# A change to a kernel

A Trainium2 kernel in raw Bass. Each change is traced through the code before it is run; then its result is given, and at the end why.

## The inputs

From the reference program:

~~~python
D_MODEL = 2048
BATCH = 1
SEQ = 256
DEPTH = 2
CHUNK = 64
GDN_HEADS = 8
GDN_HEAD_DIM = 128
GDN_WIDTH = GDN_HEADS * GDN_HEAD_DIM
GDN_CONV = 4
CONV_WIDTH = 1024
CONV_KERNEL = 31
ATT_HEADS = 8
ATT_KV_HEADS = 2
ATT_HEAD_DIM = 128
ATT_WIDTH = ATT_HEADS * ATT_HEAD_DIM
ATT_KV_WIDTH = ATT_KV_HEADS * ATT_HEAD_DIM
IDX_HEADS = 8
IDX_HEAD_DIM = 64
TOPK_MAX = 256
QBLOCK = 128
REL_BUCKETS = 32
REL_MAX_DIST = 128
N_BRANCH = 3
EPS = 1e-6
IN_SPLITS = (3 * GDN_WIDTH, GDN_WIDTH, GDN_HEADS, GDN_HEADS, 2 * CONV_WIDTH, CONV_WIDTH,
             ATT_WIDTH, ATT_KV_WIDTH, ATT_KV_WIDTH, ATT_WIDTH, IDX_HEADS * IDX_HEAD_DIM,
             IDX_HEAD_DIM, IDX_HEADS, N_BRANCH * D_MODEL)
N_IN = sum(IN_SPLITS)
kernel_name = 'hybrid_gdn_conformer_dsa_trunk'
_drawn_inputs = setup_inputs
def setup_inputs(seed: int = 0) -> dict:
    key = jax.random.key(seed)
    ks = jax.random.split(key, 24)
    d = D_MODEL
    def nrm(k, shape, scale):
        return jax.random.normal(k, shape, jnp.float32) * scale
    return {
        'x': nrm(ks[0], (BATCH, SEQ, d), 1.0),
        'c': nrm(ks[1], (BATCH, d), 1.0),
        'rel_bias': nrm(ks[2], (REL_BUCKETS, ATT_HEADS), 0.5),
        'w_ada': nrm(ks[3], (DEPTH, d, 3 * d), 0.5 * d ** -0.5),
        'b_ada': nrm(ks[4], (DEPTH, 3 * d), 0.02),
        'norm_g': 1.0 + nrm(ks[5], (DEPTH, d), 0.02),
        'w_in': nrm(ks[6], (DEPTH, d, N_IN), d ** -0.5),
        'b_gate': nrm(ks[7], (DEPTH, N_BRANCH * d), 0.02),
        'conv_a_w': nrm(ks[8], (DEPTH, GDN_CONV, 3 * GDN_WIDTH), GDN_CONV ** -0.5),
        'a_log': jnp.log(jax.random.uniform(ks[9], (DEPTH, GDN_HEADS), jnp.float32, 1.0, 16.0)),
        'dt_bias': -4.0 + nrm(ks[10], (DEPTH, GDN_HEADS), 0.5),
        'gdn_norm_g': 1.0 + nrm(ks[11], (DEPTH, GDN_HEAD_DIM), 0.02),
        'w_proj_a': nrm(ks[12], (DEPTH, GDN_WIDTH, d), GDN_WIDTH ** -0.5),
        'conv_b_w': nrm(ks[13], (DEPTH, CONV_KERNEL, CONV_WIDTH), CONV_KERNEL ** -0.5),
        'conv_b_b': nrm(ks[14], (DEPTH, CONV_WIDTH), 0.02),
        'ln_b_g': 1.0 + nrm(ks[15], (DEPTH, CONV_WIDTH), 0.02),
        'ln_b_b': nrm(ks[16], (DEPTH, CONV_WIDTH), 0.02),
        'w_proj_b': nrm(ks[17], (DEPTH, CONV_WIDTH, d), CONV_WIDTH ** -0.5),
        'q_norm_g': 1.0 + nrm(ks[18], (DEPTH, ATT_HEAD_DIM), 0.02),
        'k_norm_g': 1.0 + nrm(ks[19], (DEPTH, ATT_HEAD_DIM), 0.02),
        'w_proj_c': nrm(ks[20], (DEPTH, ATT_WIDTH, d), ATT_WIDTH ** -0.5),
        'w_out': nrm(ks[21], (DEPTH, d, d), d ** -0.5),
    }
def setup_inputs(seed=0):
    import zlib
    import numpy as np
    out = dict(_drawn_inputs(seed))
    spreads = {}
    factors = {'rel_bias': 4.21,
     'b_ada': 3.475,
     'norm_g': 7.317,
     'b_gate': 8.0,
     'gdn_norm_g': 8.0,
     'conv_b_b': 8.0,
     'ln_b_g': 8.0,
     'ln_b_b': 8.0,
     'q_norm_g': 8.0,
     'k_norm_g': 8.0}
    for name, (base, spread) in spreads.items():
        noise = np.random.default_rng([zlib.crc32(name.encode()), seed]).standard_normal(out[name].shape)
        drawn = base * np.exp(spread * noise) if base else spread * noise
        out[name] = jnp.asarray(drawn.astype(out[name].dtype))
    for name, factor in factors.items():
        out[name] = (out[name] * factor).astype(out[name].dtype)
    return out
~~~

## The kernel

This version passes the check below. Parts that the changes do not touch are left out, as marked.

~~~python
from contextlib import ExitStack
import math
import numpy as np
import concourse.bass as bass
from concourse import mybir
F32 = mybir.dt.float32
F32R = mybir.dt.float32r
ALU = mybir.AluOpType
ACT = mybir.ActivationFunctionType
AX = mybir.AxisListType
P = 128
D = 2048
T = 256
DEPTH = 2
KT = D // P
HEADS = 8
# ... lines 17 to 20 left out
TAPS_B = 31
CW = 1024
CT = CW // P
# ... lines 24 to 26 left out
BUCKETS = 32
# ... lines 28 to 30 left out
COL = {}
# ... lines 32 to 35 left out
    COL[_n] = _at
    _at += _s
N_IN = _at
MISC = IDIM + 3 * HEADS
MH = IDIM
HK = 2
GW = 512
HC = P * HK * GW
RING = 4
G_IN = KT // HK
G_PR = CT // HK
GROUPS = 2 + 1 + 1 + 4 + 6 + 2 + 2 + 2 + 12 + 12 + 4
HCL = 36 * G_IN + 12 * G_PR
# ... lines 49 to 67 left out
    def put(name, v, at=0):
# ... lines 69 to 94 left out
def trunk(nc, xt, cvec, rel_bias, w_ada, w_in, w_pa, w_pb, w_pc, w_out, params, consts, hot, out):
    ctx = ExitStack()
    with ctx:
        base = 16512
        def sb(name, kb, shape, dt=F32, off=0):
            return nc.alloc_sbuf_tensor_at(name, [P] + list(shape), dt, offset=base + int(kb * 1024) + off)
        raw = sb("raw", 0, [RING, HK, GW])
        wh = sb("wh", 16, [RING, HK, GW], F32R)
        wl = sb("wl", 32, [RING, HK, GW], F32R)
        ah = sb("ah", 48, [KT, T], F32R)
# ... lines 105 to 114 left out
        cond = tiny("cond", [KT])
        craw = tiny("craw", [KT])
        mods = tiny("mods", [2 * KT])
        gout = tiny("gout", [KT])
        gsc = tiny("gsc", [KT])
        hbg = tiny("hbg", [3 * KT])
# ... lines 121 to 134 left out
        rbt = tiny("rbt", [HEADS])
# ... lines 136 to 138 left out
        merged = sb("merged", 98, [KT, T])
# ... lines 140 to 145 left out
        pad = TAPS_B - 1
        upad = sb("upad", 170, [CT, pad + T])
# ... lines 148 to 164 left out
        glt = sb("glt", 162, [4, T])
# ... lines 166 to 184 left out
        state = sb("state", 187, [HEADS, P])
        vnew = [sb("vnew0", 191, [HEADS, P]), sb("vnew1", 94, [HEADS, P])]
        osq = sb("osq", 138, [CT, T])
        ors = sb("ors", 154, [CT, T])
# ... lines 189 to 195 stand in the diff
        hotsb = sb("hotsb", 114, [2 * T])
        rbb = sb("rbb", 116, [P])
        stage = sb("stage", 118, [2, 2 * T])
        ps = nc.alloc_psum_tensor("ps", [P, 8, 512], F32)
        pb = [ps[:, 4 + n, :] for n in range(4)]
        skew = nc.dram_tensor("skew", (HEADS, P, 2 * T), F32, kind="Internal").ap()
        x1 = nc.dram_tensor("x1", (P, KT * T), F32, kind="Internal").ap()
        sems = {}
        def sem(name):
            if name not in sems:
                sems[name] = ctx.enter_context(nc.semaphore(name))
            return sems[name]
        def c_(name, at=0, n=None):
            o, s = CON[name]
            return con[:, o + at:o + at + (n or s)]
        ident, ones = c_("ident"), c_("ones")
        def p_(layer, name, at=0, n=None):
            o, s = PAR[name]
            return par[:, layer, o + at:o + at + (n or s)]
        def spread(ap, at, shape):
            return ap.unsqueeze(at).broadcast_to(shape)
        raw_landed = [sem(f"raw_landed{n}") for n in range(RING)]
        gemm_free = [sem("gemm_free0"), sem("gemm_free1")]
# ... lines 219 to 224 stand in the diff
        GATE = {"a": 0, "b": 1, "c": 2}
        SHIFT, SCALE, GATING = 0, 1, 2
        TURN = G_IN + G_PR
        UNIT_A, UNIT_W = 4, 3
        SCALE_SIDE = UNIT_A + 3 * UNIT_W - 1
        def mod_units(layer):
            first = layer * 3 * KT
            return first, first + KT, first + 2 * KT
        def turn_units(layer, br, last):
            if br == "b":
                part = (layer, GATING, UNIT_A) if not last else (layer + 1, SHIFT, 0)
            elif br == "a":
                part = (layer + 1, SHIFT, UNIT_A) if not last else (layer + 1, SCALE, 0)
# ... lines 238 to 249 left out
        def _(sp):
            sp.dma_start(craw[:], cvec).then_inc(sem("c_landed"), 16)
            sp.dma_start(con[:], consts).then_inc(sem("con_landed"), 16)
            sp.dma_start(hotsb[0:BUCKETS, :], hot).then_inc(sem("hot_landed"), 16)
# ... lines 254 to 266 stand in the diff
                    sp.wait_ge(sem("x_done"), 4 * layer + j + 1)
                    sp.dma_start(dst.rearrange("p (k t) -> p k t", t=T)[:, 4 * j:4 * j + 4], xs[:, 4 * j:4 * j + 4]
                                 ).then_inc(sem(f"stored{j}"), 16)
                for j in range(4):
                    sp.wait_ge(sem(f"stored{j}"), 16 * (layer + 1))
            for layer in range(DEPTH):
                h0 = layer * HCL
                def stream(src, col, k0, hc, slot):
                    sp.wait_ge(sem("raw_free"), hc + 1)
                    sp.sem_inc(sem("load_issued"), 1)
                    sp.dma_start(raw[:, slot], src[layer, :, k0:k0 + HK, bass.ds(col, GW)]
                                 ).then_inc(raw_landed[slot], 16)
                def group(src, col, hc, n=G_IN, unit=None):
                    for j in range(n):
                        stream(src, col, j * HK, hc + j, j % RING)
                        if unit and j % 4 == 1:
                            unit(j // 4)
                def mod_load(l, part, kt, u, s):
                    sp.wait_ge(sem("mod_used"), u + 1)
                    sp.sem_inc(sem("load_issued"), 1)
# ... lines 287 to 305 stand in the diff
                            sp.dma_start(mraw[:, :, IDIM + HEADS:MISC],
                                         wi[layer, :, :, COL["beta"]:COL["beta"] + 2 * HEADS]
                                         ).then_inc(sem("misc_landed"), 16)
                    if name == "qc":
                        if layer > 0:
                            sp.wait_ge(sem("w_used"), h0 - 4 * G_IN + RING)
                        else:
                            for n in range(2):
                                sp.wait_ge(sem(f"skew{n}"), 16 * HEADS // 2)
# ... lines 315 to 326 left out
                for br in "cba":
                    if br == "b":
# ... lines 329 to 331 left out
                        def unit(n):
                            if n == 0:
                                sp.wait_ge(sem("o_sq"), layer + 1)
# ... lines 335 to 338 left out
                    def turn(i, last):
                        plan = turn_units(layer, br, last) if br != "c" else None
                        unit = unit2 = None
                        if plan:
                            l, part, kt = plan
                            at = passes[(part + 1) % 3] + kt
# ... lines 345 to 361 left out
                sp.wait_ge(sem("y_split"), 3 * (layer + 1))
                src = xt if layer == 0 else x1
                sp.dma_start(xs[:], src.rearrange("p (k t) -> p k t", t=T)).then_inc(sem("x_landed"), 16)
                for i in range(4):
                    unit = None
                    if layer < DEPTH - 1:
                        def unit(n):
                            for m in ((0, 1), (2,))[n]:
                                kt = UNIT_A + UNIT_W * i + m
                                mod_load(layer + 1, SCALE, kt, passes[2] + kt, kt % 2)
                    group(wo, i * GW, i * G_IN + hc, unit=unit)
                hc += 4 * G_IN
                assert hc == h0 + HCL
                if layer == DEPTH - 1:
                    store(layer)
        @block.gpsimd
# ... lines 378 to 386 stand in the diff
                    nc.gpsimd.tensor_tensor(wl[:, s], raw[:, s], wh[:, s].bitcast(F32), ALU.subtract
                                            ).then_inc(sem("w_split"), 1)
                    pool.wait_ge(sem("w_split"), i * RING + (s + 1))
                    pool.sem_inc(sem("raw_free"), 1)
        @block.scalar
        def _(act):
            A = nc.scalar
            def tanh_half(o, i, b=0.0):
                return A.activation(o, i, ACT.Tanh, bias=b, scale=0.5)
            def pairv(pair):
                return ps[:, 2 * pair:2 * pair + 2, :].rearrange("p b (c t) -> p (b c) t", t=T)
            def rounds(hc, n, s0=0):
                for j in range(n):
                    s = (s0 + j) % RING
                    uses = hc + (j - s)
                    act.wait_ge(raw_landed[s], uses * (16 // RING) + 16)
                    act.wait_ge(sem("w_used"), hc + (j + 1))
                    A.copy(wh[:, s], raw[:, s]).then_inc(sem("w_rounded"), 1)
            def root_mean(layer):
                act.wait_ge(sem("ss_ready"), layer + 1)
                A.activation(rst[:], pb[1][:, 0:T], ACT.Sqrt, bias=epsb[:, 0:1], scale=1.0 / D
                             ).then_inc(sem("rms_ready"), 1)
            act.wait_ge(sem("c_landed"), 16)
            tanh_half(cond[:], craw[:]).then_inc(sem("cond_tanh"), 1)
            act.wait_ge(sem("x_landed"), 16)
            act.wait_ge(sem("eps_ready"), 1)
            for q in range(4):
                A.activation(merged[:, 4 * q:4 * q + 4], xs[:, 4 * q:4 * q + 4], ACT.Square
                             ).then_inc(sem("sq_ready"), 1)
# ... lines 416 to 452 stand in the diff
                    act.wait_ge(sem("w_used"), hc)
                    if n == 1:
                        act.wait_ge(sem("misc_landed"), 32 * L1)
                        A.copy(mh[:], mraw[:]).then_inc(sem("mh_ready"), 1)
                    if n == 0:
                        act.wait_ge(sem("hT_ready"), 4 * L1)
                    if n < 2:
                        A.activation(sqk[:, 4 * n:4 * n + 4], pairv(n), ACT.Square)
                        A.activation(dst, pairv(n), ACT.Copy, scale=p_(layer, "q_g")).then_inc(gemm_free[n], 1)
                    elif n == 2:
# ... lines 463 to 465 left out
                        A.copy(vt[:], ps[:, 1, :].rearrange("p (c t) -> p c t", t=T)).then_inc(gemm_free[0], 1)
                    else:
                        A.copy(dst, pairv(1)).then_inc(gemm_free[1], 1)
                act.wait_ge(sem("misc_done"), L1)
                A.copy(mrow[0:MISC, :], pb[0][0:MISC, 0:T]).then_inc(sem("mrow_ready"), 1)
                A.copy(ki[0:64, :], pb[0][0:64, 0:T]).then_inc(sem("ki_ready"), 1)
# ... lines 472 to 478 left out
                tanh_half(gt2[:], tok[:, :, HEADS:2 * HEADS]).then_inc(sem("beta_tanh"), 1)
# ... lines 480 to 484 left out
                def attend_relu(qb):
                    keys = P * (qb + 1)
                    act.wait_ge(sem("idx_done"), 2 * layer + qb + 1)
                    for bnk in range(4):
                        h = (bnk % 2) * 4 + bnk // 2
                        last = A.activation(rl[:, h:h + 3:2, 0:keys],
                                            pb[bnk].rearrange("p (c t) -> p c t", t=T)[:, :, 0:keys], ACT.Relu)
                    last.then_inc(sem("relu_ready"), 1)
                def attend_exp(qb):
                    keys = P * (qb + 1)
                    act.wait_ge(sem("max_ready"), 2 * layer + qb + 1)
                    for h in range(HEADS):
                        last = A.activation(probs[:, h, 0:keys], probs[:, h, 0:keys], ACT.Exp, bias=mx[:, h:h + 1],
                                            accum_out=ssum[:, h:h + 1])
                    last.then_inc(sem("exp_ready"), 1)
# ... lines 500 to 503 left out
                def attend_pt(qb):
                    act.wait_ge(sem("pt_done"), 2 * layer + qb + 1)
                    for kt in range(qb + 1):
                        last = A.copy(pt[:, kt, :, :],
                                      ps[:, 4 + 2 * kt:6 + 2 * kt, :].rearrange("p b (c t) -> p (b c) t", t=P))
                    last.then_inc(sem("pt_ready"), 1)
# ... lines 510 to 518 left out
                def norm_rs(n):
# ... lines 520 to 523 left out
                    A.activation(nsq[n % 2][:], nsq[n % 2][:], ACT.Exp, scale=-0.5).then_inc(sem("nrs_ready"), 1)
                steps = [attend_relu, attend_exp, attend_pt, attend_out]
                for n in range(8):
# ... lines 527 to 546 left out
                    if 1 <= n <= 6:
                        act.wait_ge(sem("conv_a"), 6 * layer + n)
                        tanh_half(ctan[:], cacc[:]).then_inc(sem("conv_a_tanh"), 1)
                    if n >= 6:
                        act.wait_ge(sem("w_used"), hc)
# ... lines 552 to 556 left out
                    act.wait_ge(sem("w_used"), i * TURN + (at + G_IN))
# ... lines 558 to 595 left out
                    act.wait_ge(sem("w_used"), used)
# ... lines 597 to 618 left out
                A.activation(ors[:], ps[:, 4:8, :].rearrange("p b (c t) -> p (b c) t", t=T), ACT.Sqrt,
                             bias=epsb[:, 0:1], scale=1.0 / P).then_inc(sem("o_rms"), 1)
                rounds(hc + 1, 3, 1)
                act.wait_ge(sem("ln_out"), L1)
                tanh_half(lnt[:], ub[:]).then_inc(sem("yb_tanh"), 1)
# ... lines 624 to 627 left out
                act.wait_ge(sem("w_used"), proj_end)
                A.copy(yh[:], ub[:]).then_inc(sem("yh_ready"), 1)
# ... lines 630 to 638 left out
                act.wait_ge(sem("w_used"), hc)
                A.copy(yh[:], qg).then_inc(sem("yh_ready"), 1)
# ... lines 641 to 646 left out
                for q in range(3):
                    act.wait_ge(sem("merge_done"), 12 * layer + 9 + q)
                    A.copy(ah[:, 4 * q:4 * q + 4], merged[:, 4 * q:4 * q + 4]).then_inc(sem("mgh_ready"), 1)
                rounds(hc + 3 * TURN + G_IN, G_PR)
                act.wait_ge(sem("merge_done"), 12 * L1)
                A.copy(ah[:, 12:16], merged[:, 12:16]).then_inc(sem("mgh_ready"), 1)
# ... lines 653 to 661 left out
                if layer < DEPTH - 1:
                    act.wait_ge(sem("x_done"), 4 * L1)
                    A.activation(merged[:, 12:16], xs[:, 12:16], ACT.Square).then_inc(sem("sq_ready"), 1)
                assert hc == L1 * HCL
        @block.tensor
        def _(pe):
            M = nc.tensor
            def three(o, ls, rs, last, start):
                (lh, ll), (rh, rr) = ls, rs
                M.matmul(o, lh, rh, start=start, stop=False, skip_group_check=True)
                M.matmul(o, lh, rr, start=False, stop=False, skip_group_check=True)
                return M.matmul(o, ll, rh, start=False, stop=last, skip_group_check=True)
            def gemm(hc, gn, pair, act_, n=G_IN, kv=False, before=None, quarter=None):
                pe.wait_ge(gemm_free[pair], gn + 1)
                for j in range(n):
                    if quarter and j % 2 == 0:
                        pe.wait_ge(sem(quarter[0]), quarter[1] + j // 2 + 1)
                    pe.wait_ge(sem("w_split"), hc + (j + 1))
                    s = j % RING
                    for k in range(HK):
# ... lines 682 to 685 left out
                        for ct in range(4):
                            o = ps[:, 2 * pair + ct // 2, (ct % 2) * T:(ct % 2 + 1) * T]
                            last = kt == n * HK - 1
                            start = kt == 0 and ct % 2 == 0
                            if kv and ct >= 2:
                                tt = ct - 2
                                mm = three(o, (mv[0][:, tt * P:(tt + 1) * P], mv[1][:, tt * P:(tt + 1) * P]),
                                           (wh[:, s, k, T:2 * T], wl[:, s, k, T:2 * T]), last, start)
                            else:
# ... lines 695 to 700 stand in the diff
                pe.sem_inc(gemm_free[n], 1)
            pe.wait_ge(sem("con_landed"), 16)
            def sum_squares(layer, q):
                pe.wait_ge(sem("sq_ready"), 4 * layer + q + 1)
                for kt in range(4 * q, 4 * q + 4):
                    mm = M.matmul(pb[1][:, 0:T], ones, merged[:, kt], start=kt == 0, stop=kt == KT - 1)
                if q == 3:
# ... lines 708 to 720 stand in the diff
                                  ones[:, 0:1], start=True, stop=True)
                mm.then_inc(sem("mod_summed"), 1)
            H = (ah, al)
            Y = (yh, yl)
# ... lines 725 to 744 stand in the diff
                group(1, H)
                pe.wait_ge(sem("misc_split"), L1)
                pe.wait_ge(sem("mods_ready"), L1)
                pe.wait_ge(sem("ub_ready"), L1)
                for kt in range(KT):
                    mm = three(pb[0][0:MISC, 0:T], (mh[:, kt], ml[:, kt]), (ah[:, kt], al[:, kt]),
                               kt == KT - 1, kt == 0)
                mm.then_inc(sem("misc_done"), 1)
                def turn_misc():
                    pe.wait_ge(sem("mrow_ready"), L1)
                    for tt in range(TT):
                        mm = M.transpose(pb[1][:, tt * MISC:(tt + 1) * MISC], mrow[0:MISC, tt * P:(tt + 1) * P],
                                         c_("ident", 0, MISC)[0:MISC, :])
                    mm.then_inc(sem("misc_turned"), 1)
# ... lines 759 to 767 left out
                def index_scores(qb):
# ... lines 769 to 776 left out
                    for h in range(IH):
                        r = slice(64 * (h % 2), 64 * (h % 2) + 64)
                        o = pb[2 * (h % 2) + h // 4][:, (h // 2 % 2) * T:(h // 2 % 2) * T + keys]
                        mm = M.matmul(o, qi[r, h // 2, qb * P:(qb + 1) * P], ki[r, 0:keys], start=True, stop=True)
                    mm.then_inc(sem("idx_done"), 1)
                def logits(qb):
# ... lines 783 to 790 left out
                    for h in range(HEADS):
                        o = pb[h // 2][:, (h % 2) * T:(h % 2) * T + keys]
                        mm = M.matmul(o, qk[:, h, qb * P:(qb + 1) * P], qk[:, 8 + h // 4, 0:keys], start=True,
                                      stop=True)
                    mm.then_inc(sem("logits_done"), 1)
                def turn_probs(qb):
# ... lines 797 to 799 left out
                    for kt in range(qb + 1):
                        for h in range(HEADS):
                            mm = M.transpose(ps[:, 4 + 2 * kt + h // 4, (h % 4) * P:(h % 4 + 1) * P],
                                             probs[:, h, kt * P:(kt + 1) * P], ident)
                    mm.then_inc(sem("pt_done"), 1)
                def values(qb):
                    pe.wait_ge(sem("pt_ready"), 2 * layer + qb + 1)
                    for kv in range(KVH):
                        for kt in range(qb + 1):
                            mm = M.matmul(ps[:, 4 + kv, :], vt[:, kt, kv * P:(kv + 1) * P],
                                          pt[:, kt, 4 * kv:4 * kv + 4, :].rearrange("p h t -> p (h t)"),
                                          start=kt == 0, stop=kt == qb)
                    mm.then_inc(sem("pv_done"), 1)
                steps = [index_scores, logits, turn_probs, values]
                def norm_sums(n):
# ... lines 815 to 817 left out
                    for b in range(2):
                        mm = M.matmul(pb[2 + b], ones, nsq[n % 2][:, 2 * b:2 * b + 2].rearrange("p c t -> p (c t)"),
                                      start=True, stop=True)
                    mm.then_inc(sem("norm_ss"), 1)
# ... lines 822 to 889 left out
                def ln_sum():
# ... lines 891 to 893 left out
                    mm.then_inc(sem("ln_sum"), 1)
                def ln_var():
# ... lines 896 to 898 left out
                    mm.then_inc(sem("ln_var"), 1)
                def scan_w(c):
                    tt = c // 2
                    pe.wait_ge(sem("scan_s"), 3 * layer + c)
                    for h in range(HEADS):
                        mm = M.matmul(ps[:, 4 + h // 4, (h % 4) * P:(h % 4 + 1) * P], wT[:, h, tt],
                                      state[:, h], start=True, stop=True)
                    mm.then_inc(sem("scan_w"), 1)
                def scan_o(c):
# ... lines 908 to 913 left out
                    for h in range(HEADS):
# ... lines 915 to 917 left out
                        mm = M.matmul(o, vnew[c % 2][:, h], aT[:, h, tt, r], start=c == 0, stop=True)
                    mm.then_inc(sem("scan_o"), 1)
                    if c < NCH - 1:
                        for h in range(HEADS):
                            mm = M.matmul(ps[:, 4 + h // 4, (h % 4) * P:(h % 4 + 1) * P],
                                          kdec[:, h, tt * P:(tt + 1) * P], vnew[c % 2][:, h], start=True, stop=True)
                        mm.then_inc(sem("scan_k"), 1)
                def o_sums():
                    pe.wait_ge(sem("o_sq"), L1)
                    for b in range(4):
                        mm = M.matmul(pb[b], ones, osq[:, 2 * b:2 * b + 2].rearrange("p c t -> p (c t)"),
                                      start=True, stop=True)
                    mm.then_inc(sem("o_ss"), 1)
# ... lines 931 to 942 left out
                gn = [gn[0] + 4, gn[1] + 4]
# ... lines 944 to 951 left out
                gn = [gn[0] + 4, gn[1] + 4]
# ... lines 953 to 972 left out
        def _(dve):
            V = nc.vector
            def done(s):
                V.drain().then_inc(sem(s), 1)
            def pairv(pair):
                return ps[:, 2 * pair:2 * pair + 2, :].rearrange("p b (c t) -> p (b c) t", t=T)
            V.memset(epsb[:, 0:1], EPS)
# ... lines 980 to 987 stand in the diff
                dve.sem_inc(sem(name), 1)
            dve.wait_ge(sem("cond_tanh"), 1)
            V.scalar_tensor_tensor(cond[:], cond[:], 1.0, craw[:], ALU.add, ALU.mult)
            V.drain()
            V.tensor_scalar(cond[:], cond[:], 0.5, None, ALU.mult)
            def normed_x():
                dve.wait_ge(sem("rms_ready"), 1)
                V.reciprocal(rst[:], rst[:])
                V.drain()
# ... lines 997 to 1015 stand in the diff
                side = acc[:, which].rearrange("p (b n) -> p b n", b=4)
                wide = ps[:, 4:8, :]
                V.scalar_tensor_tensor(wide if UNIT_A <= kt < last else side,
                                       modw[s][:].rearrange("p (b n) -> p b n", b=4), cond[:, kt:kt + 1],
                                       wide if UNIT_A < kt <= last else side, ALU.mult, ALU.add
                                       ).then_inc(sem("mod_used"), 1)
            def mods_from(layer, part):
# ... lines 1023 to 1051 stand in the diff
                        V.drain()
                    for kt in range(4 * q, 4 * q + 4):
# ... lines 1054 to 1067 stand in the diff
                        for ct in range(4 * half, 4 * half + 4):
                            o = ps[:, 4 + ct // 2, (ct % 2) * T:(ct % 2 + 1) * T]
                            back = pad - n
                            w = p_(layer, "conv_b", ct * TAPS_B + back, 1)
                            if n == 0:
                                V.tensor_scalar(o, upad[:, ct, back:back + T], w, None, ALU.mult)
                            else:
                                V.scalar_tensor_tensor(o, upad[:, ct, back:back + T], w, o, ALU.mult, ALU.add)
                        V.drain()
                def conv_b_out(half):
                    for ct in range(4 * half, 4 * half + 4):
# ... lines 1079 to 1084 stand in the diff
                conv_b_out(0)
                conv_b(1, 0, CONV_MISC)
                dve.wait_ge(sem("mh_ready"), L1)
                V.tensor_tensor(ml[:], mraw[:], mh[:].bitcast(F32), ALU.subtract).then_inc(sem("misc_split"), 1)
# ... lines 1089 to 1164 left out
                def conv_a(i):
                    dve.wait_ge(sem("w_used"), hc + (i + 1) * G_IN)
# ... lines 1167 to 1177 left out
                    last.then_inc(gemm_free[i % 2], 1)
# ... lines 1179 to 1217 left out
                    dve.wait_ge(sem("w_used"), i * TURN + (at + TURN))
# ... lines 1219 to 1321 left out
                def scan_s(c):
                    dve.wait_ge(sem("scan_k"), 3 * layer + c + 1)
                    for h in range(HEADS):
                        dk = ps[:, 4 + h // 4, (h % 4) * P:(h % 4 + 1) * P]
                        if c == 0:
                            last = V.tensor_copy(state[:, h], dk)
                        else:
                            last = V.scalar_tensor_tensor(state[:, h], state[:, h], elast[:, h, c:c + 1], dk,
                                                          ALU.mult, ALU.add)
                    last.then_inc(sem("scan_s"), 1)
# ... lines 1332 to 1384 left out
                def turn_mods(i, br, last):
                    plan = turn_units(layer, br, last)
                    if plan:
                        l, part, kt = plan
                        at = passes[(part + 1) % 3] + kt
# ... lines 1390 to 1392 left out
                        for n in range(4):
                            mod_unit(k0 + (kt + n), k0 + (at + n), n % 2, 0 if part == GATING else 1 - part)
                for i in range(3):
                    turn_mods(i, "b", False)
                    merge(i, hc, 12 * layer + 4, False)
                turn_mods(3, "b", True)
                merge(3, hc, 12 * layer + 4, False)
# ... lines 1400 to 1406 stand in the diff
                last_layer = layer == DEPTH - 1
                for i in range(3):
                    turn_mods(i, "a", False)
                    merge(i, hc, 12 * layer + 8, False)
                turn_mods(3, "a", True)
                def merged_low(q):
                    dve.wait_ge(sem("mgh_ready"), 4 * layer + q + 1)
                    V.tensor_tensor(al[:, 4 * q:4 * q + 4], merged[:, 4 * q:4 * q + 4],
                                    ah[:, 4 * q:4 * q + 4].bitcast(F32), ALU.subtract
                                    ).then_inc(sem("merged_split"), 1)
                for q in range(3):
                    merged_low(q)
                merge(3, hc, 12 * layer + 8, False)
# ... lines 1420 to 1426 stand in the diff
                    if not last_layer:
                        for kt in range(UNIT_A + UNIT_W * j, UNIT_A + UNIT_W * (j + 1)):
                            mod_unit(kt, passes[2] + kt, kt % 2, 0, SCALE_SIDE)
                    hc += G_IN
                    dve.wait_ge(sem("w_used"), hc)
                    for ct in range(4):
                        n = 4 * j + ct
                        o = ps[:, 2 * (j % 2) + ct // 2, (ct % 2) * T:(ct % 2 + 1) * T]
                        last = V.scalar_tensor_tensor(xs[:, n], o, gout[:, n:n + 1], xs[:, n], ALU.mult, ALU.add)
                    last.then_inc(gemm_free[j % 2], 1)
# ... lines 1437 to 1453 left out
              "b_gate": by_channel(b_gate, 3 * KT), "conv_a": taps(conv_a_w, 24), "conv_b": taps(conv_b_w, CT),
# ... lines 1455 to 1472 left out
~~~

## The check

Each version is built for the chip and then run in the instruction-level simulator with its race detector on. The run must end, and the outputs must be finite and agree with the reference within bounds. A version can fail by a data race, a semaphore race, a deadlock, NaN or inf, wrong values, a read of memory that it has not written, or a refusal by the build. The simulator fills memory that was never written with NaN and refuses most reads of bytes that still belong to an earlier tile.

## Change 1, to the kernel above

~~~diff
--- before.py
+++ after.py
@@ -189,7 +189,7 @@
         lst = sb("lst", 170, [2, T])
         lnt = sb("lnt", 122, [CT, T])
         xs = sb("xs", 130, [KT, T])
-        adaw = [sb(f"adaw{n}", at, [D]) for n, at in enumerate((154, 162, 187, 195))]
+        adaw = [sb(f"adaw{n}", at, [4, GW]) for n, at in enumerate((154, 162, 187, 195))]
         modw = [sb("modw0", 146, [D]), sb("modw1", 162, [D])]
         acc = sb("acc", 170, [2, D])
         rst = sb("rst", 146, [T])
@@ -219,6 +219,7 @@
         ada_landed = [sem(f"ada_landed{n}") for n in range(4)]
         mod_landed = [sem(f"mod_landed{n}") for n in range(2)]
         wi = w_in.rearrange("l (k p) n -> l p k n", p=P)
+        wa = w_ada.rearrange("l (k p) n -> l p k n", p=P)
         wo = w_out.rearrange("l (k p) n -> l p k n", p=P)
         wp = {"a": w_pa.rearrange("l (k p) n -> l p k n", p=P), "b": w_pb.rearrange("l (k p) n -> l p k n", p=P),
               "c": w_pc.rearrange("l (k p) n -> l p k n", p=P)}
@@ -254,13 +255,14 @@
             sp.dma_start(rbt[0:BUCKETS, :], rel_bias).then_inc(sem("rb_landed"), 16)
             sp.dma_start(xs[:], xt.rearrange("p (k t) -> p k t", t=T)).then_inc(sem("x_landed"), 16)
             sp.dma_start(par[:], params).then_inc(sem("par_landed"), 16)
-            for part in (SHIFT, SCALE):
-                with sp.Fori(0, KT // 4) as j:
-                    for s in range(4):
-                        sp.wait_ge(sem("ada_used"), j * 4 + (part * KT + s + 1))
-                        sp.sem_inc(sem("load_issued"), 1)
-                        sp.dma_start(adaw[s][:], w_ada[0, bass.ds((j * 4 + s) * P, P), part * D:(part + 1) * D]
-                                     ).then_inc(ada_landed[s], 16)
+            def ada_quarter(q):
+                for part in (SHIFT, SCALE):
+                    for j in range(4):
+                        n = 8 * q + 4 * part + j
+                        if n >= 4:
+                            sp.wait_ge(sem("ada_used"), n - 3)
+                        sp.dma_start(adaw[j][:], wa[0, :, 4 * j:4 * j + 4, part * D + q * GW:part * D + (q + 1) * GW]
+                                     ).then_inc(ada_landed[j], 16)
             def store(layer):
                 dst = out if layer == DEPTH - 1 else x1
                 for j in range(4):
@@ -287,19 +289,30 @@
                     sp.dma_start(modw[s][:], w_ada[l, bass.ds(kt * P, P), part * D:(part + 1) * D]
                                  ).then_inc(mod_landed[s], 16)
                 hc = h0
-                for i in range(2):
-                    group(wi, i * GW + COL["glu"], hc)
-                    if i == 0 and layer > 0:
-                        store(layer - 1)
-                    group(wi, i * GW + (COL["glu"] + CW), hc + G_IN)
-                    hc += 2 * G_IN
+                first, second = COL["glu"], COL["glu"] + CW
+                if layer == 0:
+                    for q in range(4):
+                        ada_quarter(q)
+                        for col in (first, second, first + GW):
+                            for j in range(2 * q, 2 * q + 2):
+                                stream(wi, col, j * HK, hc, hc % RING)
+                                hc += 1
+                    group(wi, second + GW, hc)
+                    hc += G_IN
+                else:
+                    for i in range(2):
+                        group(wi, first + i * GW, hc)
+                        if i == 0:
+                            store(layer - 1)
+                        group(wi, second + i * GW, hc + G_IN)
+                        hc += 2 * G_IN
                 for name, n in (("qc", 2), ("kc", 1), ("qi", 1)):
                     for g in range(n):
                         group(wi, COL[name] + g * GW, hc)
                         hc += G_IN
                         if name == "qc" and g == 0:
                             if layer == 0:
-                                sp.wait_ge(sem("ada_used"), 4 + 2 * KT)
+                                sp.wait_ge(sem("ada_used"), 32)
                             sp.dma_start(mraw[:, :, 0:IDIM + HEADS],
                                          wi[layer, :, :, COL["ki"]:COL["ki"] + IDIM + HEADS]
                                          ).then_inc(sem("misc_landed"), 16)
@@ -378,9 +391,6 @@
         def _(pool):
             for n in range(RING):
                 pool.sem_inc(sem("raw_free"), 1)
-            for h in range(HEADS):
-                pool.wait_ge(sem("bias_row"), h + 1)
-                pool.dma_start(skew[h], stage[:, h % 2, :]).then_inc(sem(f"skew{h % 2}"), 16)
             with pool.Fori(0, DEPTH * HCL // RING) as i:
                 for s in range(RING):
                     pool.wait_ge(sem("w_rounded"), i * RING + (s + 1))
@@ -416,37 +426,61 @@
             root_mean(0)
             act.wait_ge(sem("rb_landed"), 16)
             act.wait_ge(sem("con_landed"), 16)
-            for h in range(HEADS):
-                if h:
-                    act.wait_ge(sem("bias_mm"), h)
-                A.activation(rbb[0:BUCKETS, :], ones[0:BUCKETS, :], ACT.Copy, scale=rbt[0:BUCKETS, h:h + 1]
-                             ).then_inc(sem("rbb_ready"), 1)
-                act.wait_ge(sem("bias_mm"), h + 1)
-                if h >= 2:
-                    act.wait_ge(sem(f"skew{h % 2}"), 16 * (h // 2))
-                A.copy(stage[:, h % 2, :], pb[2 + h % 2]).then_inc(sem("bias_row"), 1)
+            def bias_rows(h0):
+                for h in range(h0, h0 + 2):
+                    if h:
+                        act.wait_ge(sem("bias_mm"), h)
+                    A.activation(rbb[0:BUCKETS, :], ones[0:BUCKETS, :], ACT.Copy, scale=rbt[0:BUCKETS, h:h + 1]
+                                 ).then_inc(sem("rbb_ready"), 1)
+                    act.wait_ge(sem("bias_mm"), h + 1)
+                    if h >= 2:
+                        act.wait_ge(sem(f"skew{h % 2}"), 16 * (h // 2))
+                    A.copy(stage[:, h % 2, :], pb[2]).then_inc(sem("bias_row"), 1)
+                    act.wait_ge(sem("bias_row"), h + 1)
+                    act.dma_start(skew[h], stage[:, h % 2, :]).then_inc(sem(f"skew{h % 2}"), 16)
+            bias_rows(0)
             act.sem_inc(sem("prep_wT"), 1)
             for layer in range(DEPTH):
                 L1 = layer + 1
                 hc = layer * HCL
-                if layer > 0:
+                def h_high(q):
+                    act.wait_ge(sem("h_ready"), 4 * layer + q + 1)
+                    A.copy(ah[:, 4 * q:4 * q + 4], merged[:, 4 * q:4 * q + 4]).then_inc(sem("hh_ready"), 1)
+                if layer == 0:
+                    for q in range(4):
+                        rounds(hc, 2, hc % RING)
+                        h_high(q)
+                        rounds(hc + 2, 4, (hc + 2) % RING)
+                        hc += 6
+                        if q < 3:
+                            bias_rows(2 * q + 2)
+                    rounds(hc, RING)
+                    hc += RING
+                    act.wait_ge(sem("w_used"), hc)
+                    A.copy(glt[:], pairv(0)).then_inc(gemm_free[0], 1)
+                    tanh_half(pairv(1), pairv(1)).then_inc(sem("glt_ready"), 1)
+                    rounds(hc, 2)
+                    act.wait_ge(sem("glt_free"), 2)
+                    A.copy(glt[:], pairv(2)).then_inc(sem("glu_moved"), 1)
+                    rounds(hc + 2, G_IN - 2, 2)
+                    hc += G_IN
+                    act.wait_ge(sem("w_used"), hc)
+                    tanh_half(pairv(3), pairv(3)).then_inc(sem("glt_ready"), 1)
+                else:
                     root_mean(layer)
                     rounds(hc, RING)
-                for q in range(4):
-                    act.wait_ge(sem("h_ready"), 4 * layer + q + 1)
-                    A.copy(ah[:, 4 * q:4 * q + 4], merged[:, 4 * q:4 * q + 4]).then_inc(sem("hh_ready"), 1)
-                    if layer == 0 and q < 2:
-                        rounds(hc + 2 * q, 2, 2 * q)
-                hc += RING
-                for i in range(2):
-                    rounds(hc, G_IN)
-                    act.wait_ge(sem("w_used"), hc + G_IN)
-                    act.wait_ge(sem("glt_free"), 2 * layer + i + 1)
-                    A.copy(glt[:], pairv(0)).then_inc(gemm_free[0], 1)
-                    rounds(hc + G_IN, G_IN)
-                    hc += 2 * G_IN
-                    act.wait_ge(sem("w_used"), hc)
-                    tanh_half(pairv(1), pairv(1)).then_inc(sem("glt_ready"), 1)
+                    for q in range(4):
+                        h_high(q)
+                    hc += RING
+                    for i in range(2):
+                        rounds(hc, G_IN)
+                        act.wait_ge(sem("w_used"), hc + G_IN)
+                        act.wait_ge(sem("glt_free"), 2 * layer + i + 1)
+                        A.copy(glt[:], pairv(0)).then_inc(gemm_free[0], 1)
+                        rounds(hc + G_IN, G_IN)
+                        hc += 2 * G_IN
+                        act.wait_ge(sem("w_used"), hc)
+                        tanh_half(pairv(1), pairv(1)).then_inc(sem("glt_ready"), 1)
                 for n, dst in enumerate((qk[:, 0:4], qk[:, 4:8], None, qi[:])):
                     rounds(hc, G_IN)
                     hc += G_IN
@@ -695,6 +729,19 @@
                                 c = slice(ct * P, (ct + 1) * P)
                                 mm = three(o, (wh[:, s, k, c], wl[:, s, k, c]), mv, last, start)
                     mm.then_inc(sem("w_used"), 1)
+            def part_gemm(hc, pair, act_, kt0, kts, n):
+                for kt in range(kt0, kt0 + kts):
+                    j = hc + (kt - kt0) // HK
+                    if kt % HK == 0:
+                        pe.wait_ge(sem("w_split"), j + 1)
+                    s, k = j % RING, kt % HK
+                    for ct in range(4):
+                        o = ps[:, 2 * pair + ct // 2, (ct % 2) * T:(ct % 2 + 1) * T]
+                        c = slice(ct * P, (ct + 1) * P)
+                        mm = three(o, (wh[:, s, k, c], wl[:, s, k, c]), (act_[0][:, kt], act_[1][:, kt]),
+                                   kt == n * HK - 1, kt == 0 and ct % 2 == 0)
+                    if k == HK - 1:
+                        mm.then_inc(sem("w_used"), 1)
             for n in range(RING):
                 pe.sem_inc(sem("w_used"), 1)
             for n in range(2):
@@ -708,13 +755,23 @@
                     mm.then_inc(sem("ss_ready"), 1)
             for q in range(4):
                 sum_squares(0, q)
+            def bias_products(h0):
+                for h in range(h0, h0 + 2):
+                    pe.wait_ge(sem("rbb_ready"), h + 1)
+                    if h:
+                        pe.wait_ge(sem("bias_row"), h)
+                    M.matmul(pb[2], rbb[0:BUCKETS, :], hotsb[0:BUCKETS, :], start=True, stop=True
+                             ).then_inc(sem("bias_mm"), 1)
+            def ada_sum(q, part):
+                pe.wait_ge(sem("ada_summed"), 2 * q + part + 1)
+                if part == 0:
+                    pe.wait_ge(sem("bias_row"), 2 * q + 2)
+                for j in range(4 * q, 4 * q + 4):
+                    mm = M.matmul(pb[2][:, part * KT + j:part * KT + j + 1], acc[:, part, j * P:(j + 1) * P],
+                                  ones[:, 0:1], start=True, stop=True)
+                mm.then_inc(sem("ada_turned"), 1)
             pe.wait_ge(sem("hot_landed"), 16)
-            for h in range(HEADS):
-                pe.wait_ge(sem("rbb_ready"), h + 1)
-                if h >= 2:
-                    pe.wait_ge(sem("bias_row"), h - 1)
-                M.matmul(pb[2 + h % 2], rbb[0:BUCKETS, :], hotsb[0:BUCKETS, :], start=True, stop=True
-                         ).then_inc(sem("bias_mm"), 1)
+            bias_products(0)
             def mod_sum(part, half):
                 for j in range(KT):
                     mm = M.matmul(pb[0][:, part * KT + j:part * KT + j + 1], acc[:, half, j * P:(j + 1) * P],
@@ -725,20 +782,33 @@
             for layer in range(DEPTH):
                 L1 = layer + 1
                 hc = layer * HCL
-                gn = [layer * GROUPS // 2] * 2
+                gn = [layer * (GROUPS // 2 - 1)] * 2
                 def group(pair, act_, n=G_IN, **kw):
                     nonlocal hc
                     gemm(hc, gn[pair], pair, act_, n, **kw)
                     hc += n
                     gn[pair] += 1
                 if layer == 0:
-                    for part in (SHIFT, SCALE):
-                        pe.wait_ge(sem("ada_used"), 4 + (part + 1) * KT)
-                        mod_sum(part, part)
-                group(0, H, quarter=("hT_ready", 4 * layer))
-                group(1, H)
-                group(0, H)
-                group(1, H)
+                    for n in range(2):
+                        pe.wait_ge(gemm_free[n], 1)
+                    for q in range(4):
+                        for part in (SHIFT, SCALE):
+                            ada_sum(q, part)
+                        pe.wait_ge(sem("hT_ready"), q + 1)
+                        for pair in range(3):
+                            part_gemm(hc, pair, H, 4 * q, 4, G_IN)
+                            hc += 2
+                        if q < 3:
+                            bias_products(2 * q + 2)
+                    pe.wait_ge(sem("bias_row"), HEADS)
+                    part_gemm(hc, 3, H, 0, KT, G_IN)
+                    hc += G_IN
+                    gn = [1, 1]
+                else:
+                    group(0, H, quarter=("hT_ready", 4 * layer))
+                    group(1, H)
+                    group(0, H)
+                    group(1, H)
                 group(0, H)
                 group(1, H)
                 group(0, H, kv=True)
@@ -980,8 +1050,6 @@
             V.memset(epsb[:, 1:2], 4 * EPS)
             V.memset(epsb[:, 2:3], P * EPS)
             done("eps_ready")
-            for n in range(4):
-                dve.sem_inc(sem("ada_used"), 1)
             for n in range(2):
                 dve.sem_inc(sem("mod_used"), 1)
             for name in ("glt_free", "gate_free", "zt_free"):
@@ -997,19 +1065,22 @@
                 for q in range(4):
                     V.tensor_tensor(merged[:, 4 * q:4 * q + 4], xs[:, 4 * q:4 * q + 4],
                                     spread(rst[:], 1, [P, 4, T]), ALU.mult)
-            for part in (SHIFT, SCALE):
-                V.memset(acc[:, part], 0.0)
-                with dve.Fori(0, KT // 4) as j:
-                    for s in range(4):
-                        V.drain()
-                        dve.wait_ge(ada_landed[s], j * 16 + 16 * (part * 4 + 1))
-                        V.scalar_tensor_tensor(acc[:, part], adaw[s][:], cond[:, bass.ds(j * 4 + s, 1)],
-                                               acc[:, part], ALU.mult, ALU.add).then_inc(sem("ada_used"), 1)
-                if part == SHIFT:
-                    normed_x()
-            dve.wait_ge(sem("par_landed"), 16)
-            dve.wait_ge(sem("con_landed"), 16)
-            V.tensor_scalar(hbg[:], p_(0, "b_gate"), 0.5, None, ALU.mult)
+            def ada_part(q, part):
+                wide, side = pb[3], acc[:, part, q * GW:(q + 1) * GW]
+                V.drain()
+                for kt in range(KT):
+                    j, m = kt // 4, kt % 4
+                    if m == 0:
+                        dve.wait_ge(ada_landed[j], 16 * (2 * q + part + 1))
+                    o = wide if kt < KT - 1 else side
+                    if kt == 0:
+                        u = V.tensor_scalar(o, adaw[j][:, m], cond[:, kt:kt + 1], None, ALU.mult)
+                    else:
+                        u = V.scalar_tensor_tensor(o, adaw[j][:, m], cond[:, kt:kt + 1], wide, ALU.mult, ALU.add)
+                    if m == 3:
+                        u.then_inc(sem("ada_used"), 1)
+                    V.drain()
+                dve.sem_inc(sem("ada_summed"), 1)
             def mod_unit(kt, u, s, which, last=KT - 1):
                 V.drain()
                 dve.wait_ge(mod_landed[s], (u - s) * 8 + 16)
@@ -1023,29 +1094,48 @@
                 dst = gout[:] if part == GATING else mods[:, part * KT:(part + 1) * KT]
                 return V.tensor_tensor(dst, pb[0][:, part * KT:(part + 1) * KT],
                                        p_(layer, "b_ada", part * KT, KT), ALU.add)
+            def layer_mods(layer):
+                dve.wait_ge(sem("mod_summed"), 3 * layer)
+                mods_from(layer, SCALE).then_inc(sem("mods_ready"), 1)
+                V.drain()
+                V.scalar_tensor_tensor(gsc[:], mods[:, KT:2 * KT], 1.0, p_(layer, "norm_g"), ALU.add, ALU.mult)
+                V.drain()
+                dve.wait_ge(sem("rms_ready"), layer + 1)
+                V.reciprocal(rst[:], rst[:])
+                V.drain()
+            def quarter_mods(q):
+                part = slice(4 * q, 4 * q + 4)
+                dve.wait_ge(sem("ada_turned"), 2 * q + 2)
+                for n in (SHIFT, SCALE):
+                    at = n * KT + 4 * q
+                    last = V.tensor_tensor(mods[:, at:at + 4], pb[2][:, at:at + 4], p_(0, "b_ada", at, 4), ALU.add)
+                if q == 3:
+                    last.then_inc(sem("mods_ready"), 1)
+                V.drain()
+                V.scalar_tensor_tensor(gsc[:, part], mods[:, KT + 4 * q:KT + 4 * q + 4], 1.0,
+                                       p_(0, "norm_g", 4 * q, 4), ALU.add, ALU.mult)
+                V.drain()
             for layer in range(DEPTH):
                 L1 = layer + 1
                 hc = layer * HCL + RING
                 passes = mod_units(layer)
                 if layer > 0:
                     V.tensor_scalar(hbg[:], p_(layer, "b_gate"), 0.5, None, ALU.mult)
-                dve.wait_ge(sem("mod_summed"), 3 * layer + 2)
-                if layer == 0:
-                    mods_from(layer, SHIFT)
-                mods_from(layer, SCALE).then_inc(sem("mods_ready"), 1)
-                V.drain()
-                V.scalar_tensor_tensor(gsc[:], mods[:, KT:2 * KT], 1.0, p_(layer, "norm_g"), ALU.add, ALU.mult)
-                V.drain()
-                if layer > 0:
-                    dve.wait_ge(sem("rms_ready"), L1)
-                    V.reciprocal(rst[:], rst[:])
-                    V.drain()
+                    layer_mods(layer)
                 def h_low(q):
                     dve.wait_ge(sem("hh_ready"), 4 * layer + q + 1)
                     V.tensor_tensor(al[:, 4 * q:4 * q + 4], merged[:, 4 * q:4 * q + 4],
                                     ah[:, 4 * q:4 * q + 4].bitcast(F32), ALU.subtract).then_inc(sem("hT_ready"), 1)
                 for q in range(4):
-                    if layer > 0:
+                    if layer == 0:
+                        ada_part(q, SHIFT)
+                        if q == 0:
+                            normed_x()
+                            dve.wait_ge(sem("par_landed"), 16)
+                            dve.wait_ge(sem("con_landed"), 16)
+                        ada_part(q, SCALE)
+                        quarter_mods(q)
+                    else:
                         for kt in range(4 * q, 4 * q + 4):
                             V.scalar_tensor_tensor(merged[:, kt], xs[:, kt], gsc[:, kt:kt + 1], rst[:], ALU.mult,
                                                    ALU.mult)
@@ -1054,14 +1144,20 @@
                         m = V.tensor_scalar(merged[:, kt], merged[:, kt], gsc[:, kt:kt + 1] if layer == 0 else 1.0,
                                             mods[:, kt:kt + 1], ALU.mult, ALU.add)
                     m.then_inc(sem("h_ready"), 1)
-                    if q:
+                    if layer == 0:
+                        h_low(q)
+                    elif q:
                         h_low(q - 1)
-                h_low(3)
+                if layer > 0:
+                    h_low(3)
                 V.memset(upad[:, :, 0:pad], 0.0)
                 def glu(i):
                     dve.wait_ge(sem("glt_ready"), 2 * layer + i + 1)
-                    V.scalar_tensor_tensor(upad[:, 4 * i:4 * i + 4, pad:], pairv(1), 1.0, glt[:], ALU.add, ALU.mult
-                                           ).then_inc(gemm_free[1], 1)
+                    pair = 3 if layer == 0 and i else 1
+                    u = V.scalar_tensor_tensor(upad[:, 4 * i:4 * i + 4, pad:], pairv(pair), 1.0, glt[:], ALU.add,
+                                               ALU.mult)
+                    if pair == 1:
+                        u.then_inc(gemm_free[1], 1)
                     done("glt_free")
                 def conv_b(half, n0, n1):
                     for n in range(n0, n1):
@@ -1079,6 +1175,8 @@
                         V.tensor_scalar(ub[:, ct], ps[:, 4 + ct // 2, (ct % 2) * T:(ct % 2 + 1) * T], 0.5,
                                         p_(layer, "conv_bb", ct, 1), ALU.mult, ALU.add)
                 glu(0)
+                if layer == 0:
+                    dve.wait_ge(sem("glu_moved"), 1)
                 conv_b(0, 0, CONV_EARLY)
                 glu(1)
                 conv_b(0, CONV_EARLY, TAPS_B)
@@ -1400,7 +1498,7 @@
                 hc += 4 * TURN
                 dve.wait_ge(sem("yh_ready"), 3 * layer + 3)
                 V.tensor_tensor(yl[:], qg, yh[:].bitcast(F32), ALU.subtract).then_inc(sem("y_split"), 1)
-                dve.wait_ge(sem("mod_summed"), 3 * layer + 3)
+                dve.wait_ge(sem("mod_summed"), 3 * layer + 1)
                 mods_from(layer, GATING)
                 V.drain()
                 V.tensor_scalar(gout[:], gout[:], 0.5, None, ALU.mult)
@@ -1420,7 +1518,7 @@
                 merged_low(3)
                 hc += 4 * TURN
                 if not last_layer:
-                    dve.wait_ge(sem("mod_summed"), 3 * layer + 4)
+                    dve.wait_ge(sem("mod_summed"), 3 * layer + 2)
                     mods_from(layer + 1, SHIFT)
                 dve.wait_ge(sem("x_landed"), 16 * (L1 + 1))
                 for j in range(4):
~~~

### Trace

1. Hunks in order.
- adaw becomes [4, GW], 8 KiB at the same four offsets; the view wa is added.
- sp: the ada Fori loop becomes ada_quarter(q), gated by ada_used. The layer-0 glu streams are interleaved in quarters. The mraw wait becomes ada_used 32.
- pool loses the skew DMAs. act gains them in bias_rows, always on pb[2].
- act gains a layer-0 branch using pairs 0 to 3 and glu_moved.
- pe gains part_gemm, bias_products, ada_sum on pb[2], and gn = layer * 23.
- dve loses the ada_used priming, the ada loop and three lines after it. It gains ada_part (pb[3], acc), layer_mods and quarter_mods. glu(1) reads pair 3; mod_summed waits drop by 2.

2. Adaw slots. `n = 8*q + 4*part + j` and `if n >= 4: sp.wait_ge(sem("ada_used"), n - 3)`. For n=4, slot 0 waits for 1, which is the increment at kt=3 of the first part. n=16 waits 13, the release of n=12, also slot 0. n=31 waits 28, the release of n=27. DVE waits `16 * (2*q + part + 1)`: 16 first, 128 last, and each slot gets eight loads. The total is 8 × 4 = 32, as the mraw wait expects. Sizes match: 4 × 512 × 4 = 8192 bytes.

3. Chunks and slots. Layer 0 streams six chunks per quarter, then eight: 24 + 8 = 32, so HCL holds. Act rounds(0,2,0), then rounds(2,4,2): at j=2, s=0, uses=4, the wait is 32, the second landing of slot 0. At q=3, hc=18: rounds(18,2,2), rounds(20,4,0). Then rounds(24,4) makes hc=28, and `w_used` 28 less the 4 primed means 24 chunks done, covering pairs 0 to 2. rounds(30,6,2) starts at s=2, uses=28, wait 128: chunk 30 is slot 2's eighth use. The final wait of 36 means 32 chunks done. These counts are consistent.

4. Can the queues lock? Chunk 4 needs raw slot 0 freed, which follows rounds(0,2) without any h dependency. Rounding chunk 4 needs chunk 0 used, so hT_ready 1, which follows h_high(0), earlier on act. bias_rows(2) needs bias_mm 3, which pe issues after quarter 0's six chunks, already rounded. At q=1 sp needs chunks 6 and 7 split; act rounds those before h_high(1). No cycle appears.

5. Bank 6. bias_products waits for bias_row h before overwriting. ada_sum(q, 0) waits for bias_row 2q+2: 2 first, 8 last. quarter_mods(q) reads after ada_turned 2q+2, and the next bias products follow hT_ready q+1, after that read. Pair 3 comes after bias_row 8 and hT_ready 4, so banks 6 and 7 have no remaining reader. Bank 7's `wide` is used by dve alone until then.

6. Banks 4 and 5. root_mean reads bank 5 before rms_ready, normed_x waits for it, and hT_ready 1 follows, so pair 2 is ordered after. `act.wait_ge(sem("glt_free"), 2)` then `glu_moved` moves pair 2 out before conv_b(0) writes banks 4 and 5. Accumulation starts at kt=0, even ct; no other matmul enters banks 0 to 5 between quarters.

7. Overlaps: glt (162 to 166 KiB) lies over adaw[1], and upad lies over acc. The glt write follows 24 used chunks, hence all ada_part reads. The upad memset follows ada_turned 8 in quarter_mods(3). Both are ordered.

8. gemm_free. Each pair is primed once and freed once for the glu phase, as `if pair == 1` excludes pair 3. gn=[1,1] then waits for 2. One group fewer per pair turns 48/2 = 24 into 23. mod_summed in layer 0 is now 1, 2, 3 for GATING, SHIFT, SCALE, and layer_mods(1) waits for 3; gating in layer 1 waits for 4.

9. ada_summed. `V.drain()` stands before `dve.sem_inc(sem("ada_summed"), 1)`. The Trainium skill, on PSUM, warns that a sequencer increment after an engine instruction is not completion, and recommends putting it on the drain. Whether the sequencer passes a separate drain before the engine is idle is not said. This stays an unresolved risk, not a finding.

10. Operands of ada_part: adaw SBUF input, cond [P,1] scalar, wide as the only PSUM input, fp32 output. That is legal for VectorE. The first unit writes wide without reading it, and the last writes acc, so removing `V.memset(acc[:, part], 0.0)` leaves no unwritten read.

11. Now the other removed dve lines:
`dve.wait_ge(sem("par_landed"), 16)`, `dve.wait_ge(sem("con_landed"), 16)` and `V.tensor_scalar(hbg[:], p_(0, "b_gate"), 0.5, None, ALU.mult)`. Both waits return in the q == 0 branch after normed_x. Does the hbg write return? ada_part, layer_mods, quarter_mods and the loop over q contain none.

12. The only other printed write is under `if layer > 0: V.tensor_scalar(hbg[:], p_(layer, "b_gate"), ...)`, so layer 0 has none. In the old code the pre-loop line supplied layer 0 and this one supplied layer 1. hbg holds `3 * KT` halved gate biases, for the three branches. The reads are in lines left out; `tanh_half(o, i, b=0.0)` with scale 0.5 could take such a halved bias. Layer 0 needs it, since its b_gate is in params and its branches are gated like layer 1's.

13. Consequence: hbg is a tiny tile that is unwritten in layer 0. The first gate activation would take a [P,1] bias from bytes never written, which the simulator holds as NaN. No wait can close that, because no producer exists in the printed code. If nothing refuses the read itself, NaN spreads through the gates to merged and x1.

14. Weighing: slots, chunk counts, banks and semaphore totals close, and the drain/sem_inc order is only a possibility. The lost layer-0 hbg write is present on every schedule. The forecast is a never-written read at the first layer-0 gate, with NaN as the visible symptom; the alternative label is E. The remaining doubt is that hbg's reads are not printed.

Verdict before the run: it reads memory that it has not written, or goes out of bounds (chance of passing: 6 in 100).

### Result

The version read memory that it had not written, or went out of bounds.

~~~text
RuntimeError: Attempt to read data for sbuf tensor hbg_61 (id: 18) accessed memory that's uninitialized
~~~

## Trying a fix

Steps 11 to 13 found this: the message's `hbg_61` is the `hbg` tile, left without a layer-0 producer. The halved `b_gate` write must return; behind the `par_landed` wait in the `q == 0` branch is the earliest restored place where its `par` source is present.

~~~diff
--- before.py
+++ after.py
@@ -1134,4 +1134,5 @@
                             dve.wait_ge(sem("par_landed"), 16)
                             dve.wait_ge(sem("con_landed"), 16)
+                            V.tensor_scalar(hbg[:], p_(0, "b_gate"), 0.5, None, ALU.mult)
                         ada_part(q, SCALE)
                         quarter_mods(q)
~~~

The write fills all `3 * KT` columns of `hbg` once in layer 0, and layer 1 keeps its own. The drain that opens `ada_part(q, SCALE)` follows it, well before `h_ready`, so gate readers should be ordered behind it as before. It takes no new space and moves no count. The remaining risk is a second fault past the first gate: layer 1's `gemm_free` and `mod_summed` totals, which step 8 found to close, rest partly on lines left out. Chance of passing: 82 in 100.

The patched version passed the check.

The run confirms that the single restored write cures the refused `hbg` read and that no second fault showed behind it; the patched version was not run on a chip. The patch adds no wait and gives up no part of the change. The write could also stand before the layer loop, with its `par_landed` wait moved there. Lines left out still hide the reader, and the run does not identify it.

## Why change 1 failed

By the stated check, a version can fail by a read of SBUF bytes that it has not written, as the read of `hbg` does here. Before the change, the write stood ahead of the layer loop, so layer 0 had its halved `b_gate` whatever the branch on `layer`. On a chip, a run without it would likely be harmed too (not run): the reader would take whatever bytes lay there.

The trace in hindsight. Steps 11 and 12 decided it, and their lists of removed lines and remaining writes hold.

Step 14 errs in "with NaN as the visible symptom": the message is a refused read of uninitialized bytes, and no NaN is reported.

Steps 12 and 13 infer the reader, which is left out; the message confirms that `hbg` is read unwritten, but not by which instruction.

Step 9's doubt, a drain followed by a separate `sem_inc` on `ada_summed`, also stands in the patched version. The pass clears it in the simulator only. Putting the increment on the drain, as `done` does, would remove the doubt.

To carry over. When setup code is moved from before a layer loop into a per-layer branch, list every statement in the removed block and find its new place, or the reason that it is no longer needed. A tile whose only remaining write is under `if layer > 0` needs another write before layer 0 reads it, if layer 0 does.
